# A change to a kernel

A Trainium2 kernel in Tile. Each change is traced through the code before it is run; then its result is given, and at the end why.

## The inputs

From the reference program:

~~~python
D_MODEL = 1024
BATCH = 1
SEQ = 512
DEPTH = 2
DEC_BATCH = 1
DEC_SEQ = 32
PAST_LEN = 128
CHUNK = 64
N_MEM = 256
BRANCH = 2 * D_MODEL
MIX_W = 3 * D_MODEL // 2
MEM_W = D_MODEL // 2
MEM_HEADS = 4
MEM_HD = MEM_W // MEM_HEADS
RW_HD = 64
RW_HEADS = MIX_W // RW_HD
LORA = 64
RW_PROJ = 3 * MIX_W + 2 * LORA
RW_IN = RW_PROJ + MEM_W + BRANCH
DF_HD = 64
DF_HEADS = MIX_W // (2 * DF_HD)
DF_VD = 2 * DF_HD
DF_IN = 3 * MIX_W + MEM_W + BRANCH
Q_BLOCK = 128
N_RWKV = (DEPTH + 1) // 2
N_DIFF = DEPTH // 2
EPS = 1e-6
GN_EPS = 64e-5
NEG_INF = -1e30
kernel_name = 'hybrid_rwkv7_diffattn_stream_step'
~~~

The reference program's inputs, by name, type and shape:

~~~text
x_prompt: float32 [1, 512, 1024]
mem_prompt: float32 [1, 256, 1024]
x_sample: float32 [1, 32, 1024]
state_rwkv: float32 [1, 1, 24, 64, 64]
state_shift: float32 [1, 1, 4736]
cache_k: float32 [1, 1, 128, 12, 128]
cache_v: float32 [1, 1, 128, 12, 128]
cache_mem_k: float32 [2, 1, 256, 4, 128]
cache_mem_v: float32 [2, 1, 256, 4, 128]
norm_w: float32 [2, 1024]
mem_norm_w: float32 [2, 1024]
w_mem_k: float32 [2, 1024, 512]
w_mem_v: float32 [2, 1024, 512]
w_out: float32 [2, 2048, 1024]
final_norm_w: float32 [1024]
rw_in: float32 [1, 1024, 7296]
rw_mu: float32 [1, 4736]
rw_w0: float32 [1, 1536]
rw_w_up: float32 [1, 64, 1536]
rw_a0: float32 [1, 1536]
rw_a_up: float32 [1, 64, 1536]
rw_k_k: float32 [1, 1536]
rw_k_a: float32 [1, 1536]
rw_r_k: float32 [1, 24, 64]
rw_ln_w: float32 [1, 1536]
rw_ln_b: float32 [1, 1536]
df_in: float32 [1, 1024, 7168]
df_lq1: float32 [1, 64]
df_lk1: float32 [1, 64]
df_lq2: float32 [1, 64]
df_lk2: float32 [1, 64]
df_subln: float32 [1, 128]
~~~

## The kernel

This version passes the check below. Parts that the changes do not touch are left out, as marked.

~~~python
import math
from contextlib import ExitStack
from itertools import chain, islice
import concourse.bass as bass
import concourse.tile as tile
from concourse import mybir
from concourse.masks import make_identity
F32 = mybir.dt.float32
F32R = mybir.dt.float32r
BF16 = mybir.dt.bfloat16
I32 = mybir.dt.int32
AF = mybir.ActivationFunctionType
ALU = mybir.AluOpType
AX = mybir.AxisListType
P = 128
# ... lines 16 to 18 left out
TS = 32
# ... lines 20 to 24 left out
NMEM = 256
# ... lines 26 to 87 left out
ZW = 9 * P
class Queue:
    def __init__(self, trunk, engine):
        self.trunk, self.engine, self.last = trunk, engine, None
# ... lines 92 to 94 left out
class Trunk:
# ... lines 96 to 128 left out
    def columns(self, par, name, pool=None, tag="m"):
        src, n = par
        out = self.c.tile([P, n], F32, name=name)
        ps = (pool or self.psm).tile([P, 512], F32, tag=tag, name="ps_par")
# ... lines 133 to 159 left out
    def consts_rwkv(self, c):
        nc, a = self.nc, self.a
        mk = c.tile([P, 2, P], BF16, name="mk")
        self.mk = mk
        nc.gpsimd.memset(mk[:], 1.0)
        for par in range(2):
            for half in range(2):
                strict = (half == 1) if par == 0 else (half == 0)
                for rb in (0, 64):
                    v = mk[rb : rb + 64, par, half * 64 : half * 64 + 64]
# ... lines 170 to 199 left out
        for at, w in ((64, 1.0), (96, -2.0), (98, 1.0), (100, 1.0)):
# ... lines 201 to 213 left out
        for t in self.zr[:2] + [self.bk]:
# ... lines 215 to 232 left out
    def weights(self, src, c0):
# ... lines 234 to 236 left out
        for fn, _ in todo:
            fn()
        return w
    def used(self):
        if self.early:
            w, todo = self.split(self.early.pop(0))
            for fn, _ in todo:
# ... lines 244 to 247 left out
    def split(self, raw):
# ... lines 249 to 251 left out
        for q in range(2):
            k = slice(q * KT // 2, (q + 1) * KT // 2)
# ... lines 254 to 260 left out
    def until(self, fn):
        while any(f is fn for f, _ in self.later):
# ... lines 263 to 274 left out
    def gemm(self, blocks, xs, evac, cols=T, parts=2):
# ... lines 276 to 278 left out
        for s in range(parts):
            ps = self.psg.tile([P, 512], F32, tag="g", name="ps_g")
            out = ps[:, :h]
            v = slice(s * h, s * h + h)
# ... lines 283 to 291 left out
    def steps(self, w, evac):
        for v in (slice(0, TH), slice(TH, T)):
            if len(self.open) > 1:
                self.until(self.open.pop(0))
            ps = self.psg.tile([P, 512], F32, tag="g", name="ps_g")
# ... lines 297 to 306 left out
    def inputs(self):
# ... lines 308 to 310 left out
        with ExitStack() as ctx:
# ... lines 312 to 317 left out
            wm += [self.zr[i // 2][:, i % 2 * 512 : i % 2 * 512 + 512] for i in range(4)]
            def memory(c):
                for i in range(2):
                    f = slice(c * D // 2, c * D // 2 + D // 2)
# ... lines 322 to 361 left out
            pk = [self.psg.tile([P, 512], F32, tag="g", name="ps_g") for _ in range(3)]
            pk.append(self.psx.tile([P, 512], F32, tag="x", name="ps_x"))
# ... lines 364 to 367 left out
            def turn(k):
                ps = ps_mt[k] = self.psm.tile([P, 512], F32, tag="m", name="ps_mt")
# ... lines 370 to 428 left out
            roots(slice(0, 5))
# ... lines 430 to 434 left out
            ps = self.psm.tile([P, 512], F32, tag="m", name="ps_rb")
# ... lines 436 to 442 left out
            roots(slice(5, 7))
# ... lines 444 to 450 left out
            ps = self.psm.tile([P, 512], F32, tag="m", name="ps_ts")
# ... lines 452 to 468 left out
            self.first36 = [self.psg.tile([P, 512], F32, tag="g", name="ps_g") for _ in range(2)]
            for k in range(KT):
                if k < KT - 1:
                    normed(k + 1)
                for t, x in ((hi, self.hh), (hi, self.hl), (lo, self.hh)):
                    for ps, v in zip(self.first36, (slice(0, TH), slice(TH, T))):
# ... lines 475 to 478 left out
                if k > 2 and k < 7:
                    self.mem_out(0, 0, k - 3, tk[k - 3], out, self.psm, "m")
# ... lines 481 to 488 left out
    def memory(self, m):
        mh, ml = self.mem_tiles()
        for k in range(0, KT, 2):
            f = slice(k, k + 2)
# ... lines 493 to 495 left out
    def shifted(self, j, tag, bufs, w=None):
# ... lines 497 to 516 left out
        if w is None:
            if j == NPROJ - 1:
                for ps, v in zip(self.first36, (slice(0, TH), slice(TH, T))):
# ... lines 520 to 528 left out
    def lora_in(self):
# ... lines 530 to 533 left out
        for q, t in enumerate(self.lora):
            h, l = slice(64 * q, 64 * q + 64), slice(64 - 64 * q, 128 - 64 * q)
# ... lines 536 to 539 left out
    def load_up(self, pr):
        self.up = up = self.rp.tile([P, 2, P], F32, tag="r4", name="up", bufs=1)
        for q, n in enumerate(("rw_w_up", "rw_a_up")):
            for rows in (slice(0, 64), slice(64, P)):
# ... lines 544 to 548 left out
    def rw_prep(self, st, rkv):
# ... lines 550 to 560 left out
        for q in range(2):
            h = slice(64 * q, 64 * q + 64)
            self.ve.tensor_tensor(uz[h, q, :], up[h, q, :], uh[h, q, :].bitcast(F32), ALU.subtract)
        yield
        pss = self.psm.tile([P, 512], F32, tag="m", name="ps_ss")
# ... lines 566 to 572 left out
        pss = self.psm.tile([P, 4, 32], F32, tag="m", name="ps_s4")
# ... lines 574 to 577 left out
        def turned(q, s, dst, bias):
            h = slice(s * TH, s * TH + TH)
            ps = self.psm.tile([P, 512], F32, tag="m", name="ps_wa")
# ... lines 581 to 588 left out
        ch = lambda t: t[:, : 8 * 65].rearrange("p (c w) -> p c w", w=65)
        cum = p.tile([P, CW], F32, tag="cum", name="cum", bufs=1)
        self.ve.memset(cum[:].rearrange("p (c w) -> p c w", w=65)[:, :, 0:1], 0.0)
        self.ae.activation(ch(cum[:])[:, :, 1:], th[:, :TP].rearrange("p (c w) -> p c w", w=64), AF.Copy, bias=1.0)
        self.ae.activation(cum[:, 521:CU], th[:, TP:], AF.Copy, bias=1.0)
        yield
        turned(1, 0, ta, self.ha0)
        yield
        turned(1, 1, ta, self.ha0)
        if pr + 1 < NPAIR:
            self.load_up(pr + 1)
        yield
        self.ve.tensor_tensor_scan(cum[:, :CU], self.smask[:, :CU], cum[:, :CU], 0.0, ALU.mult, ALU.add)
        yield
        rr = self.rr
        if pr > 2:
            self.split_roots()
        yield
        de = p.tile([P, CW], F32, tag="de", name="de", bufs=1)
        di = cum
        self.ae.activation(de[:, :CU], cum[:, :CU], AF.Exp, scale=-KAPPA)
        self.ae.activation(di[:, :CU], cum[:, :CU], AF.Exp, scale=KAPPA)
        yield
        pst = self.psx.tile([P, 512], F32, tag="x", name="ps_rt")
        self.te.transpose(pst[:, :P], rr[:].bitcast(F32), self.ident[:])
        r4 = p.tile([P, P], F32R, tag="uh", name="r4", bufs=1)
        self.ae.copy(r4[:], pst[:, :P])
        yield
        st["dl"] = dl = self.rb.tile([P, 9], F32, tag="dl", name="dl", bufs=4)
        self.ve.tensor_copy(dl[:, :8], ch(de[:])[:, :, 64])
        self.ve.tensor_copy(dl[:, 8:9], de[:, CU - 1 : CU])
        st["zr"] = zr = self.zr[pr % 3]
        bk = self.bk
        ch4 = lambda t: t[:, : 8 * 65].rearrange("p (i a w) -> p i a w", a=2, w=65)
        tok = lambda t: t[:, :TP].rearrange("p (i a w) -> p i a w", a=2, w=64)
        quad = lambda t: t[:, :1024].rearrange("p (i q w) -> p i q w", q=4, w=64)
        def decayed(dst, z, x, d, o):
            q = quad(dst[:])
            ov = q[:, :, 1:3, :] if z else q[:, :, 0:4:3, :]
            self.ve.tensor_tensor(ov, tok(x[:]), ch4(d[:])[:, :, :, o : o + 64], ALU.mult)
            so = 1024 + 64 if z else 1024
            self.ve.tensor_tensor(dst[:, so : so + 32], x[:, TP:], d[:, 520 + o : 552 + o], ALU.mult)
        yield
        r = rkv["r"]()
        decayed(zr, 0, r, de, 1)
        yield
        nk = p.tile([P, T], F32, tag="nk", name="nk", bufs=1)
        for q, c0, n in ((0, 0, TP), (1, TP, TS)):
            psb = (self.psx if q else self.psm).tile([P, 512], F32, tag="x" if q else "m", name="ps_b")
            for i in range(4) if q == 0 else (4,):
                m = P if i < 4 else TS
                self.te.matmul(psb[:, i % 4 * P : i % 4 * P + m], self.hs4[:, i, :], r4[:, P - m :], start=True, stop=True)
            self.ve.scalar_tensor_tensor(nk[:, c0 : c0 + n], k[:, c0 : c0 + n], col(self.nkk), psb[:, :n],
                                         ALU.mult, ALU.mult)
        yield
        kf = p.tile([P, T], F32, tag="tmp", name="kf", bufs=2)
        self.ae.activation(kf[:], ta[:], AF.Identity, bias=col(self.omka), scale=col(self.ka2))
        yield
        na = p.tile([P, T], F32, tag="tmp", name="na", bufs=2)
        self.ae.activation(na[:], ta[:], AF.Copy, bias=-0.5, scale=-0.5)
        decayed(zr, 1, nk, de, 0)
        yield
        k2 = k
        spare = nc.gpsimd if pr > 2 else self.ve
        self.ve.tensor_tensor(k2[:], k[:], kf[:], ALU.mult)
        yield
        ba = p.tile([P, T], F32, tag="ta", name="ba", bufs=1)
        self.ve.tensor_tensor(ba[:], nk[:], na[:], ALU.mult)
        yield
        decayed(bk, 1, ba, di, 1)
        yield
        decayed(bk, 0, k2, di, 1)
        st["at"] = at = self.at[pr % 3]
        mk = self.mk[:].rearrange("p a (f c) -> p (a f) c", f=2)
        for q in range(2):
            yield
            ps = [self.psm.tile([P, 4, 2, 64], F32, tag="m", name="ps_at") for _ in range(2)]
            for j in range(4):
                c, i, a = 4 * q + j, j // 2, j % 2
                for h in range(2):
# ... lines 669 to 674 stand in the diff
                    mk.unsqueeze(2).to_broadcast([P, 4, 2, 64]), ALU.mult)
            if q == 0:
                yield
                rkk = p.tile([P, T], F32, tag="tmp", name="rkk", bufs=2)
# ... lines 679 to 692 stand in the diff
                o = (64 if e == 0 else 0) + 32 * b
                n = (e * 2 + b) * 8
                self.se.dma_start(sc1[n : n + 8].rearrange("b s t -> s b t"),
                                  at[o : o + 32, e, 1 - e].rearrange("p i h t -> p (i h) t")[:, :, 32 * b : 32 * b + 32])
        self.se.dma_start(sc1[32:34].rearrange("h s t -> s h t"), ats[64:96, 1, :, :32])
        st["sc1"] = sc1
        st["bv"] = bv = self.bv[pr % 4]
        for s in range(2):
            yield
            v = rkv["v"]()
            h = slice(s * TH, s * TH + TH)
            psq = self.psm.tile([P, 512], F32, tag="m", name="ps_q")
            self.te.matmul(psq[:, :TH], hb[:], rkk[:, h], start=True, stop=True)
            self.ve.tensor_tensor(bv[:, h], psq[:, :TH], v[:, h], ALU.mult)
        st["bt"], st["sv"] = bt, sv = [None] * 3, [None, None, self.svs[pr % 3]]
        yield
        self.ae.activation(bv[:], bv[:], AF.Identity, bias=col(self.lnb))
        ps = self.psm.tile([P, 512], F32, tag="m", name="ps_bts")
        self.te.transpose(ps[:, :P], bk[:, 1024:ZW], self.ident[:])
        self.te.transpose(ps[:, P : 2 * P], v[:, T - P :], self.ident[:])
        bt[2] = self.rb.tile([P, 1, P], F32, tag="bts", name="bts", bufs=2)
        self.ae.copy(bt[2][:, 0, :], ps[:, :P])
        self.ae.copy(sv[2][:TS, 0, :], ps[P - TS :, P : 2 * P])
        for q in range(2):
            yield
            if q:
                ps = self.psm.tile([P, 512], F32, tag="m", name="ps_v")
                for i in range(4):
                    self.te.transpose(ps[:, i * P : i * P + P], v[:, i * P : i * P + P], self.ident[:])
                pv = ps[:].rearrange("p (j c) -> p j c", j=4)
                for u in range(2):
                    if u:
                        yield
                    sv[u] = self.rb.tile([P, 4, P], F32, tag="sv", name="sv", bufs=4)
                    self.ae.copy(sv[u][:64, 0:4:2, :], pv[:64, 2 * u : 2 * u + 2])
                    self.ae.copy(sv[u][64:, 1:4:2, :], pv[64:, 2 * u : 2 * u + 2])
                yield
            ps = self.psm.tile([P, 512], F32, tag="m", name="ps_bt")
            for j in range(4):
                c = 4 * q + j
                self.te.transpose(ps[:, j * P : j * P + P], bk[:, c * P : c * P + P], self.ident[:])
            bt[q] = self.rb.tile([P, 4, P], F32, tag="bt", name="bt", bufs=4)
            self.ae.copy(bt[q][:], ps[:].rearrange("p (j c) -> p j c", j=4))
    def rw_invert(self, st):
        nc, p, sc1 = self.nc, self.rb, st["sc1"]
        if st["pr"] == 1:
            m3 = self.sg2[: NCL * NBLK, :1024].rearrange("p (s t) -> p s t", t=32)
            u3 = self.rk0.tile([P, 10, 64], F32, tag="gsq", name="u3r", bufs=1)
            u3 = u3[: NCL * NBLK].rearrange("p a b -> p (a b)")[:, : self.nr * 32].rearrange("p (n t) -> p n t", t=32)
        else:
            m3 = p.tile([NCL * NBLK, 32, 32], F32, tag="m3", name="m3", bufs=1)[:]
            u3 = p.tile([NCL * NBLK, self.nr, 32], F32, tag="u3", name="u3", bufs=1)[:]
        st["u3"] = u3
        for q in range(NCL):
            self.se.dma_start(m3[q * 32 : q * 32 + 32], sc1[:32])
            self.se.dma_start(m3[96 + 2 * q : 98 + 2 * q], sc1[32:])
        nc.gpsimd.tensor_copy(u3, self.ui[:])
        tm = p.tile([NCL * NBLK, self.nr, 32], F32, tag="tm", name="tm", bufs=1)
        for kx in range(31):
            n = kx // NCL + 1
            wd = 31 - kx
            sh = [NCL * NBLK, n, wd]
            nc.gpsimd.tensor_tensor(tm[:, :n, :wd], u3[:, :n, kx : kx + 1].to_broadcast(sh),
                                    m3[:, kx : kx + 1, kx + 1 :].to_broadcast(sh), ALU.mult)
            nc.gpsimd.tensor_tensor(u3[:, :n, kx + 1 :], u3[:, :n, kx + 1 :], tm[:, :n, :wd], ALU.add)
    def rw_back(self, st):
        u3 = st["u3"]
        st["sc2"] = [self.dp.tile([m, 32, 32], F32, tag=f"sc2{m}", name=f"sc2{m}", bufs=2) for m in (32, 2)]
        for o, t in zip((0, 96), st["sc2"]):
            m = t.shape[0]
            for q in range(NCL):
                n = len(range(q, 32, NCL))
                self.se.dma_start(t[:, q : 32 : NCL, :], u3[o + q * m : o + q * m + m, :n, :])
    def rw_at(self, st):
        at, ats, sc2 = st["at"], st["ats"], st["sc2"]
        for e in range(2):
            o = 64 if e == 0 else 0
            for b in range(2):
                n = (e * 2 + b) * 8
                u = slice(o + 32 * b, o + 32 * b + 32)
                self.se.dma_start(at[u, e, 1 - e].rearrange("p i h t -> p (i h) t")[:, :, 32 * b : 32 * b + 32],
                                  sc2[0][n : n + 8].rearrange("b s t -> s b t"))
        self.se.dma_start(ats[64:96, 1, :, :32], sc2[1].rearrange("h s t -> s h t"))
    def rw_merge(self, st):
        at, p = st["at"], self.rb2
        ab = [at[:, e, 1 - e].rearrange("p i h t -> p (i h) t") for e in range(2)]
        B = [slice(0, 32), slice(32, 64)]
        rows = [(slice(64, 96), slice(96, 128)), (slice(0, 32), slice(32, 64))]
# ... lines 781 to 785 left out
        ps = self.psx.tile([P, 512], F32, tag="x", name="ps_w1")
# ... lines 787 to 793 left out
        ps = self.psx.tile([P, 512], F32, tag="x", name="ps_w2")
# ... lines 795 to 799 left out
    H = [slice(0, 64), slice(64, P)]
    def place(self, st, c):
        at, ats, sv, bt = (st[n] for n in ("at", "ats", "sv", "bt"))
        e = c % 2
        zs, ro = (self.H[1], self.H[0]) if e == 0 else (self.H[0], self.H[1])
        A = [at[:, e, f, c // 2] if c < 8 else ats[:, f] for f in (1 - e, e)]
        return e, zs, ro, A, sv[c // 4][:, c % 4, :], bt[c // 4][:, c % 4, :]
    def rw_values(self, st):
        avz, H = self.avz, self.H
        for sets in (((0, 8),), ((1, 3, 5, 7), (2, 4, 6))):
            yield
            ps = [self.psm.tile([P, 4, P], F32, tag="m", name=f"ps_v{cs[0]}") for cs in sets]
            for j in range(len(sets[0])):
                for h in range(2):
                    for q, cs in zip(ps, sets):
                        if j < len(cs):
                            _, zs, ro, A, cv, _ = self.place(st, cs[j])
                            self.te.matmul(q[zs, j, H[h]], A[0][ro, h, :], cv[ro, H[h]], start=True, stop=True)
            for q, cs in zip(ps, sets):
                e, zs = self.place(st, cs[0])[:2]
                i = slice(0, 5, 4) if cs[0] == 0 else slice(cs[0] // 2, 4)
                self.ae.copy(avz[zs, e, i, :], q[zs, : len(cs)])
    def outputs(self, st, cs, ps, i):
        for h in range(2):
            for c in cs:
                _, _, ro, A, cv, _ = self.place(st, c)
                self.te.matmul(ps[ro, i, self.H[h]], A[1][:, h, :], cv[:, self.H[h]], start=True, stop=True)
    def chunk(self, st, c, S, Snew):
# ... lines 828 to 831 left out
        ps = self.psc.tile([P, 4, P], F32, tag="c", name="ps_c")
        rhs = self.avz[:, e, i, :]
        sd = None
        if c:
            self.te.matmul(ps[:, 0, :], st["zr"][:, c * P : c * P + P], S[:], start=True, stop=True)
# ... lines 837 to 861 left out
    def rw_sample(self, st):
# ... lines 863 to 867 left out
        ps = self.psm.tile([P, 4, P], F32, tag="m", name="ps_si")
        self.te.transpose(ps[:, 0, :], sl[:], self.ident[:])
        S = p.tile([P, P], F32, tag="ssi", name="ssi", bufs=1)
# ... lines 871 to 874 left out
    def rw_outputs(self, st):
        nc, pr, yt = self.nc, st["pr"], st["yt"]
        yield
        ps = self.psx.tile([P, 4, P], F32, tag="x", name="ps_yc")
# ... lines 879 to 896 left out
    def shift_out(self):
        ps = self.psm.tile([P, 512], F32, tag="m", name="ps_sh")
# ... lines 899 to 903 left out
    def state_out(self, S, dst):
        nc, p = self.nc, self.rk0
        ps = self.psm.tile([P, 4, P], F32, tag="m", name="ps_so")
        self.te.transpose(ps[:, 0, :], S[:], self.ident[:])
        so = p.tile([P, 64], F32, tag="so", name="so", bufs=1)
        for h in range(2):
            hc = slice(64 * h, 64 * h + 64)
# ... lines 911 to 927 left out
    def gate(self, src, c0):
        self.gates += 1
        sg, _, evac = self.gate_evac(self.gates)
# ... lines 931 to 938 left out
    def rw_finish(self, st):
# ... lines 940 to 958 left out
        for q, c0, n in ((0, 0, TP), (1, TP, TS)):
            ps = (self.psm if q else self.psx).tile([P, 512], F32, tag="m" if q else "x", name="ps_y")
# ... lines 961 to 1003 left out
        ps = ps_pool.tile([P, 512], F32, tag=ps_tag, name="ps_mkt")
# ... lines 1005 to 1034 left out
    def mem_block(self, i, kind, h, mh, ml, w, out, ps_pool, ps_tag):
# ... lines 1036 to 1038 left out
        ps = self.psg.tile([P, 512], F32, tag="g", name="ps_g")
# ... lines 1040 to 1049 left out
    def softmax(self, ps, n, p, pt=None):
# ... lines 1051 to 1065 left out
    def mem_steps(self, st, i, h, p, two):
        nc, a = self.nc, self.a
        yield
        mk = p.tile([P, NMEM], F32, tag="mhk", name="mhk", bufs=two)
# ... lines 1070 to 1077 left out
        self.se.dma_start(mk[:], self.mem[i, 0][h][:])
# ... lines 1079 to 1082 left out
        ps = self.psm.tile([P, 512], F32, tag="m", name="ps_ck")
# ... lines 1084 to 1087 left out
        def scores(tiles):
            ps = self.psm.tile([P, 512], F32, tag="m", name="ps_mm")
            for u, t in enumerate(tiles):
                c = min(t * P, T - P)
                self.te.matmul(ps[:, u * NMEM : u * NMEM + NMEM], st["q"][:, c : c + P], (mk if t < 4 else ck)[:],
# ... lines 1093 to 1107 left out
        def turned(tiles, pt, _):
            k = len(tiles)
            ps = self.psm.tile([P, 512], F32, tag="m", name="ps_mt2")
# ... lines 1111 to 1137 left out
        pool, tag = (self.psm, "m") if self.ordered else (self.psg, "g")
# ... lines 1139 to 1165 left out
    def w_out(self, i, p, order, consume, extra=None, o=None):
# ... lines 1167 to 1172 left out
        def ahead(n):
            for _ in range(n):
# ... lines 1175 to 1184 left out
        ws, ps = {}, {}
        halves = [slice(0, TH), slice(TH, T)]
        def products():
            for k, q, gs, last in units:
# ... lines 1189 to 1192 left out
                if q == 0 and k not in ps:
                    pool, tag = (self.psc, "c") if k == 1 else (self.psg, "g")
                    ps[k] = [pool.tile([P, 512], F32, tag=tag, name="ps_g") for _ in range(2)]
# ... lines 1196 to 1224 left out
    def token_rms(self, sums, p, tiles=range(5)):
        nc = self.nc
        ps = self.psx.tile([P, 512], F32, tag="x", name="ps_n")
# ... lines 1228 to 1231 left out
        v = slice(tiles[0], tiles[-1] + 1)
# ... lines 1233 to 1237 left out
    def layer0(self, mem):
# ... lines 1239 to 1244 left out
        with ExitStack() as ctx:
            cpool = self.pool("rwc", 1, ctx=mctx, side="right")
            ca, ma = (ctx.enter_context(ExitStack()) for _ in range(2))
            self.rp = self.pool("rwa", 1, ctx=ca, side="right")
            self.bk = self.rp.tile([P, ZW], F32, name="bk")
# ... lines 1250 to 1259 left out
            rkv = [{} for _ in range(NPAIR)]
# ... lines 1261 to 1297 left out
            def add_mems(i, kind, hl):
                src, out = self.mem_source(i, kind)
                for h in range(MH):
                    def make(wt, h=h):
                        yield from self.mem_block(i, kind, h, *hl(), wt, out, self.psm, "m")
                    add(None, src, h * P, make)
            mems, came, made = [{} for _ in range(MH)], [], {}
# ... lines 1305 to 1335 left out
            def stream():
                raws = [self.load(*b[:2]) for b in blocks[:2]]
                wt = self.split(raws.pop(0))
                for _ in wt[1]:
                    self.put_off(*_)
                for i, (_, _, make) in enumerate(blocks):
# ... lines 1342 to 1346 left out
                    for _ in nxt[1] if nxt else ():
                        self.put_off(*_)
# ... lines 1349 to 1354 left out
            def fill(n, each=6):
                while n > 0:
                    for _ in range(min(n, each)):
# ... lines 1358 to 1377 left out
            self.zr.append(self.rb2.tile([P, ZW], F32, name="zr2"))
# ... lines 1379 to 1382 left out
            self.pads(self.zr[2])
# ... lines 1384 to 1398 left out
            for pr in range(NPAIR):
                mplan = MPLAN.get(pr, ())
                kept = KEPT if pr + 3 == NPAIR else 0
                took = [HOP + sum(us for x in y for kind, d, us, _ in x if 0 <= pr + d < NPAIR) for y in PLAN]
                load = [HOPV[k % 3] + sum(us for x in y for kind, d, _, us in x if 0 <= pr + d < NPAIR) for k, y in enumerate(PLAN)]
# ... lines 1404 to 1445 left out
                if pr + 3 == NPAIR:
                    for _ in range(3):
# ... lines 1448 to 1463 left out
        with ExitStack() as ctx:
            p = self.pool("wo0", 1, ctx=ctx)
            sums = p.tile([P, T], F32, name="sums")
            xs, again = [], self.mem_again(mh, ml)
            def rows(k):
                if k < KT:
                    x = p.tile([P, 5, P], F32, tag="xr", name="xr", bufs=2)
                    f = slice(k * P, k * P + P)
# ... lines 1472 to 1475 left out
            def residual(k, vs):
                if vs[0].start == 0:
                    rows(k + 1)
                for v in vs:
                    ps = self.psm.tile([P, 512], F32, tag="m", name="ps_x")
# ... lines 1481 to 1494 left out
            def both():
                yield from main
                for _ in range(2):
# ... lines 1498 to 1512 left out
            for _ in both:
# ... lines 1514 to 1518 left out
            kv = chain(*(self.mem_kv(1, mh, ml, kind, self.psm, "m") for kind in range(2)))
            next(kv)
            pr = [self.psc.tile([P, 512], F32, tag="c", name="ps_r") for _ in range(2)]
# ... lines 1522 to 1535 left out
            for _ in kv:
# ... lines 1537 to 1551 left out
    def layer1(self):
# ... lines 1553 to 1558 left out
        with ExitStack() as ctx:
            with ExitStack() as c2:
# ... lines 1561 to 1568 left out
                for t in self.kz:
                    for m in range(2):
                        r = slice(64 - 64 * m, P - 64 * m)
# ... lines 1572 to 1583 left out
            sums = p.tile([P, T], F32, name="sums")
            ys = [p.tile([P, D], F32, name=f"fy{i}") for i in range(5)]
            rows = [P] * 4 + [TS]
            def transposed(s, pool, tag, tiles=range(5)):
                for i in tiles:
# ... lines 1589 to 1592 left out
                    yield i, slice(P - rows[i], P), ps
            def consume(k, ps, v):
                x = self.x1[:, k, v]
                if k == KT - 1:
# ... lines 1597 to 1601 left out
                    if not v.start:
                        pn.append(begun((0, 1), self.psx, "x"))
# ... lines 1604 to 1608 left out
                if k == 3 and v.start:
                    for i, n, pf in transposed(0, [self.psm] * 5, "mmmmm"):
# ... lines 1611 to 1623 left out
            def finish(tiles):
# ... lines 1625 to 1628 left out
                v = slice(tiles[0], tiles[-1] + 1)
                self.rsqrt(rs[:, v], ps[:, : len(tiles)], p, f"tm_t{tiles[0]}")
                for i, n, pf in transposed(1, [self.psm, self.psm, self.psc, self.psm, self.psg], "mmcmg", tiles):
# ... lines 1632 to 1635 left out
            for _ in self.w_out(1, p, order, consume, o=made)[0]:
                pass
        self.hctx.close()
    def block(self, w, c0, evac, pieces=()):
# ... lines 1640 to 1645 left out
        for _, fn in pieces:
            fn()
    def groups(self, w, p, mp, nlam, aside, free):
        late = []
        for hg in range(3):
# ... lines 1651 to 1654 left out
            def gate(c0, pieces):
                self.gates += 1
                sg, _, evac = self.gate_evac(self.gates)
                self.block(w, 3 * MIXW + 512 + c0, evac, pieces)
                return sg
            for j, (parts, it) in enumerate(heads):
# ... lines 1661 to 1670 left out
                if j == 3 and hg < 2:
                    mem = [self.mem_turn(1, 2 * hg + i, mp) for i in range(2)]
                    for _ in range(2):
# ... lines 1674 to 1722 left out
    def diff_head(self, gr, j, p, nlam):
        h, o = 4 * gr["hg"] + j, self.o
        st, rows = {}, [slice(0, 64), slice(64, P)]
# ... lines 1726 to 1747 left out
        def turned(x, n):
            t = p.tile([P, 4, P], F32, tag="kt" if n == 4 else "vt", name="kt" if n == 4 else "vt", bufs=n - 3)
            ps = self.psm.tile([P, 512], F32, tag="m", name="ps_kv")
# ... lines 1751 to 1755 left out
        def scores(t):
            n, S = (t + 1) * P, []
            for m in range(2):
                ps = self.psc.tile([P, 512], F32, tag="c", name="ps_s")
                c = slice(t * P, t * P + P)
# ... lines 1761 to 1767 left out
        def probs(t):
            n = (t + 1) * P
            ps = self.psm.tile([P, 512], F32, tag="m", name="ps_aT")
# ... lines 1771 to 1774 left out
        def weighted(t):
            aT, ot = st["aT", t], st["ot"]
            po = self.psx.tile([P, 512], F32, tag="x", name="ps_o")
# ... lines 1778 to 1782 left out
        def steps():
# ... lines 1784 to 1793 left out
            if j == 0:
                ps = self.psm.tile([P, 512], F32, tag="m", name="ps_ckT")
# ... lines 1796 to 1804 left out
            ps = self.psm.tile([P, 512], F32, tag="m", name="ps_sc")
# ... lines 1806 to 1813 left out
            ps = self.psm.tile([P, 512], F32, tag="m", name="ps_kvs")
# ... lines 1815 to 1838 left out
    def diff_end(self, gr, nlam):
        hg, p, ssb, vs, ss, o = gr["hg"], self.dfp, gr["ssb"], gr["vs"], gr["ss"], self.o
        _, srs = self.softmax([ssb[:, m, :] for m in range(2)], P + TS, p, ssb)
# ... lines 1842 to 1846 left out
        ps = self.psm.tile([P, 512], F32, tag="m", name="ps_saT")
# ... lines 1848 to 1853 left out
        po = self.psx.tile([P, 512], F32, tag="x", name="ps_os")
        for j in range(4):
            rj = slice(32 * j, 32 * j + 32)
            self.te.matmul(po[rj, :P], aT[:, rj], gr["cv"][:, j, :], start=True, stop=False,
                             tile_position=(0, 32 * j))
        for j in range(4):
            rj = slice(32 * j, 32 * j + 32)
# ... lines 1861 to 1871 left out
        psT = self.psx.tile([P, 512], F32, tag="x", name="ps_osT")
# ... lines 1873 to 1876 left out
        while True:
# ... lines 1878 to 1881 left out
            ps = self.psm.tile([P, 512], F32, tag="m", name="ps_oT")
# ... lines 1883 to 1893 left out
    def run(self):
        PS = bass.MemoryType.PSUM
        self.dp = self.pool("scr", 1, space=bass.MemoryType.DRAM)
        self.psg = self.pool("psg", 3, space=PS)
        self.psm = self.pool("psm", 2, space=PS)
        self.psx = self.pool("psx", 1, space=PS)
# ... lines 1900 to 1904 left out
        self.te, self.ve, self.ae, self.se = (Queue(self, e) for e in (nc.tensor, nc.vector, nc.scalar, nc.sync))
        self.c = self.pool("const", 1)
        self.hctx = ExitStack()
        hp = self.pool("h", 1, ctx=self.hctx, side="right")
        self.hh = hp.tile([P, KT, T], F32R, name="hh")
        self.hl = hp.tile([P, KT, T], F32R, name="hl")
# ... lines 1911 to 1916 left out
        self.zr = [self.rb.tile([P, ZW], F32, name=f"zr{i}") for i in range(2)]
        self.at = [self.rb.tile([P, 2, 2, 4, 2, 64], F32, name=f"at{i}") for i in range(2)]
# ... lines 1919 to 1941 left out
def kernel(**inputs):
# ... lines 1943 to 1947 left out
    for name in _INS:
        v = _np.ascontiguousarray(inputs[name])
        arrays[f"in_{name}_dram"] = v
        args.append(nc.dram_tensor(f"in_{name}_dram", v.shape, mybir.dt.from_np(v.dtype), kind="ExternalInput").ap())
    for i, shape in enumerate(_OUTS):
        args.append(nc.dram_tensor(f"out_{i}_dram", shape, F32, kind="ExternalOutput").ap())
# ... lines 1954 to 1957 left out
~~~

## The check

Each version is built for the chip and then run in the instruction-level simulator with its race detector on. The run must end, and the outputs must be finite and agree with the reference within bounds. A version can fail by a data race, a semaphore race, a deadlock, NaN or inf, wrong values, a read of memory that it has not written, or a refusal by the build. The simulator fills memory that was never written with NaN and refuses most reads of bytes that still belong to an earlier tile. Tile gives a tile its slot at its first write; tiles of one tag take their slots in the order in which the code first writes them, while other ready work may be reordered; a deadlock over slots is found when the kernel is built.

## Change 1, to the kernel above

~~~diff
--- before.py
+++ after.py
@@ -669,6 +669,11 @@
                     hp = slice(64 * h, 64 * h + 64)
                     self.te.matmul(ps[h][:, 2 * a : 2 * a + 2, i, :], bk[hp, c * P : c * P + P],
                                    zr[hp, c * P : c * P + P], start=True, stop=True)
+            if q:
+                pa = [pool.tile([P, 512], F32, tag=tag, name="ps_ats") for pool, tag in ((self.psx, "x"), (self.psg, "g"))]
+                for h in range(2):
+                    hp = slice(64 * h, 64 * h + 64)
+                    self.te.matmul(pa[h][:, :P], bk[hp, 1024:ZW], zr[hp, 1024:ZW], start=True, stop=True)
             for h in range(2):
                 self.ve.tensor_tensor(
                     at[:].rearrange("p a f i h c -> p (a f) i h c")[:, :, 2 * q : 2 * q + 2, h, :], ps[h][:],
@@ -679,14 +684,10 @@
                 spare.tensor_tensor(rkk[:], r[:], k2[:], ALU.mult)
                 hb = p.tile([P, P], F32, tag="hb", name="hb", bufs=1)
                 self.ae.activation(hb[:], self.hblk[:], AF.Copy, scale=col(self.rk))
-        yield
         st["ats"] = ats = self.rb.tile([P, 2, 2, 64], F32, tag="ats", name="ats", bufs=3)
-        ps = [self.psm.tile([P, 512], F32, tag="m", name="ps_ats") for _ in range(2)]
         for h in range(2):
-            hp = slice(64 * h, 64 * h + 64)
-            self.te.matmul(ps[h][:, :P], bk[hp, 1024:ZW], zr[hp, 1024:ZW], start=True, stop=True)
-        for h in range(2):
-            self.ve.tensor_tensor(ats[:, :, h, :], ps[h][:, :P].rearrange("p (f c) -> p f c", f=2), mk[:, :2], ALU.mult)
+            self.ve.tensor_tensor(ats[:, :, h, :], pa[h][:, :P].rearrange("p (f c) -> p f c", f=2), mk[:, :2], ALU.mult)
+        yield
         sc1 = self.dp.tile([NBLK, 32, 32], F32, tag="sc1", name="sc1", bufs=2)
         for e in range(2):
             for b in range(2):
~~~

### Trace

1. The diff, hunk by hunk.
- Hunk 1: inside `for q in range(2)`, at q = 1 only, two PSUM tiles `pa` are taken from `psx` (tag "x") and `psg` (tag "g"). The two matmuls on `bk[hp, 1024:ZW]` and `zr[hp, 1024:ZW]` move here, ahead of the `at` evacuations.
- Hunk 2: the `yield` before `ats`, the two `psm` "m" tiles and their matmuls go. The `ats` products read `pa[h][:, :P]`. A `yield` now stands after them, before `sc1`.

2. Shapes and legality. `ZW = 9 * P` = 1152, so `1024:ZW` is 128 columns. For h = 0 both operands start at partition 0, for h = 1 at partition 64, with K = 64, M = 128, N = 128. The output `[128, 128]` fp32 takes 512 bytes of a 2 KiB bank. The VectorE product has one PSUM input, `pa[h]`, and one SBUF input, `mk[:, :2]`, which the Trainium skill's "PSUM — Partial Sum Buffer" allows; its warning concerns two PSUM inputs. `pa` is bound at q = 1 and stays visible after the loop.

3. Are the operands written before the earlier matmuls? `decayed` writes `dst[:, so : so + 32]`: `zr` columns 1024..1055 (z = 0) and 1088..1119 (z = 1), and `bk` likewise through `decayed(bk, 1, ba, di, 1)` and `decayed(bk, 0, k2, di, 1)`. All four calls precede the q loop. The padding columns belong to setup code whose body is left out, and that setup precedes `rw_prep` in either order. Nothing printed between the new and the old position writes `bk` or `zr`, so the values are equal.

4. Bank collision? The same skill page says two TensorE writes from different row tiles of one tiling mode into one bank and quadrant collide. The h = 0 and h = 1 matmuls are different row tiles. They write `pa[0]` and `pa[1]`, from two pools, hence two banks. The TensorE neighbours are the `ps[0]` and `ps[1]` matmuls, in the two live "m" slots. The last one is j = 3, h = 1 into `ps[1]`, followed by h = 0 into `pa[0]`: four live tiles, four banks. `start=True, stop=True` clears the written-bits of its own bank only, so no foreign group is touched.

5. PSUM space. Both new tiles are `[P, 512]` fp32 under existing tags: `psg` 3, `psm` 2, `psx` 1. No tag and no slot size grows, so the bank count is unchanged.

6. Can the single "x" slot close a cycle within `rw_prep`? Earlier "x" tiles here are `pst`, read at once by `self.ae.copy(r4[:], pst[:, :P])`, and `psb` at q = 1, read at once by the `scalar_tensor_tensor` into `nk`. Both readers are traced before `pa[0]` is written. After the write come two `at` products; the `if q == 0:` branch with its `yield` is skipped; then the `ats` products read `pa`. With the `yield` moved below them, write and read of `pa` fall in one segment, for pr = 0, a middle pair and the last pair alike.

7. Can another generator hold "x" across that segment with its reader traced later? `ps_w1`, `ps_w2`, `ps_yc` and `ps_y` use the slot, and their reading lines are left out. Within `rw_prep`, `pst` and `psb` also take "x" directly after a `yield`, which limits what another holder can keep, but at other points of the schedule. The lines do not decide it at this point.

8. The "g" slots. `steps` limits itself: `if len(self.open) > 1: self.until(self.open.pop(0))` precedes each `self.psg.tile`. With open = 2 it finishes one, then allocates, so at most two "g" tiles from `steps` stay unevacuated, and three slots leave one for `pa[1]`. That slot is released by the `ats` product in the same segment. `first36` holds two "g" tiles until `shifted` handles `NPROJ - 1`; two plus one is again three. `mem_block` and `gemm` also take "g", with their evacuations left out.

9. Does the `ats` slot block the release of `pa`? `ats` has `bufs=3`, and its first write moves one `yield` earlier. For pr = 0..2 slots are free. From pr = 3 the write needs the readers of pair pr − 3 (`rw_at`, `rw_values`, `outputs` among them) done. `self.at[pr % 3]` is rewritten for the same pair at q = 0, two segments before, and `place` hands out `at` and `ats` to the same stages. The schedule `PLAN` is left out; the count of yields is unchanged.

10. Removed waits. The old matmuls waited for the `at` products to free the "m" slots; they now need only `bk`, `zr` and a free slot. The `sc1` DMAs still follow the writes of `at` and `ats`, and Tile draws those edges from the access history, as no manual semaphore appears.

11. Weighing. No fault in values, legality, banks or space follows from the printed lines. The only open risk is a slot deadlock on "x" or "g", possible but not shown. The riskiest new access is the matmul into `pa[1]`; `if len(self.open) > 1:` and the moved `yield` close it. The forecast is a pass.

Verdict before the run: it passes the check (chance of passing: 77 in 100).

### Result

The version passed the check. It also gave the right result on a Trainium2 chip.

## Why change 1 passed

A near version failed with a data race:

~~~text
PsumBankConflict: PSUM bank conflict (core 0): PE WRITE(ps_ats_1118) and the earlier PE WRITE(ps_ats_1118) both use PSUM bank 5, partitions 0-31, and nothing orders them: the earlier instruction is PE instruction #464 and engine PE is only synchronized with PE instructions through #439. PSUM collision: two Tensor Engine matmuls from different row tiles (stationary operands at SBUF partitions 0 and 64, tiling mode 64x128) write the same PSUM bank quadrant (partitions 0-127 and 0-127) without ordering. The PE array runs different row tiles of one tiling mode concurrently; on trn2 this is NRT error 1004 (PSUM_COLLISION) at 4 or more fp32 columns per matmul and silently wrong sums at 1-2 columns [cut]
~~~

From that version to this one:

~~~diff
--- before.py
+++ after.py
@@ -671,8 +671,8 @@
                                    zr[hp, c * P : c * P + P], start=True, stop=True)
             if q:
-                pa = self.psx.tile([P, 512], F32, tag="x", name="ps_ats")
+                pa = [pool.tile([P, 512], F32, tag=tag, name="ps_ats") for pool, tag in ((self.psx, "x"), (self.psg, "g"))]
                 for h in range(2):
                     hp = slice(64 * h, 64 * h + 64)
-                    self.te.matmul(pa[:, h * P : h * P + P], bk[hp, 1024:ZW], zr[hp, 1024:ZW], start=True, stop=True)
+                    self.te.matmul(pa[h][:, :P], bk[hp, 1024:ZW], zr[hp, 1024:ZW], start=True, stop=True)
             for h in range(2):
                 self.ve.tensor_tensor(
@@ -687,5 +687,5 @@
         st["ats"] = ats = self.rb.tile([P, 2, 2, 64], F32, tag="ats", name="ats", bufs=3)
         for h in range(2):
-            self.ve.tensor_tensor(ats[:, :, h, :], pa[:, h * P : h * P + P].rearrange("p (f c) -> p f c", f=2), mk[:, :2], ALU.mult)
+            self.ve.tensor_tensor(ats[:, :, h, :], pa[h][:, :P].rearrange("p (f c) -> p f c", f=2), mk[:, :2], ALU.mult)
         yield
         sc1 = self.dp.tile([NBLK, 32, 32], F32, tag="sc1", name="sc1", bufs=2)
~~~

The change holds because the two moved matmuls write different PSUM banks. For h = 0 the operands `bk[hp, 1024:ZW]` and `zr[hp, 1024:ZW]` start at partition 0, for h = 1 at partition 64: two row tiles, each writing all 128 output partitions, back to back on TensorE. The deciding rule is in the Trainium skill, "PSUM — Partial Sum Buffer": TensorE writes from different row tiles of one tiling mode into one bank and quadrant collide, and software has to keep them apart. The message agrees, down to error 1004 at 4 or more fp32 columns; these matmuls write 128.

The near version took one tile, `pa = self.psx.tile([P, 512], F32, tag="x", name="ps_ats")`, and wrote `pa[:, h * P : h * P + P]`: columns 0..127 and 128..255, disjoint bytes of one bank. The message names both writes `ps_ats_1118`, bank 5, stationary operands at partitions 0 and 64, nothing ordering them.

The line that keeps this version right is `for pool, tag in ((self.psx, "x"), (self.psg, "g"))`: one tile per h, from two pools. The original had the same protection through two live "m" tiles. Those slots are occupied at the new position by the `ps_at` pair, whose readers are written later, hence the other pools. The chip run also gave the right result.

The trace in hindsight. Step 4 decided it: it named the row-tile rule and closed it with "from two pools, hence two banks", the line the near version lacks. One detail is false: step 9 lists `rw_at` among the readers of `ats`, but its DMA `self.se.dma_start(ats[64:96, 1, :, :32], sc2[1].rearrange("h s t -> s h t"))` writes `ats`; the slot still has to wait for that access, so the step's conclusion stands. Step 11 ranked the slot risk on "g" above the bank collision, whereas the near version's run failed on the bank. Steps 3, 7, 8 and 9 rested on left-out lines: the padding setup, the readers of the other "x" tiles, the bodies of `steps`, `gemm` and `mem_block`, and `PLAN`. The build passing settles the slot doubts on "x", "g" and `ats` for this schedule.

To carry over. When matmuls whose operands start at different partitions (0 and 64) are moved to other PSUM tiles, check that each row tile still writes its own bank, since disjoint columns of one tile are not enough. Check also that each borrowed tag has a slot whose earlier readers are written before the new write.
